# A change to a kernel

A Trainium2 kernel in Tile. Each change is traced through the code before it is run; then its result is given, and at the end why.

## The inputs

From the reference program:

~~~python
D_MODEL = 1024
BATCH = 1
SEQ = 1024
DEPTH = 1
CHUNK = 64
Q_BLOCK = 128
NORM_EPS = 1e-6
DA_HEADS = 4
DA_QK_DIM = 64
DA_V_DIM = 2 * DA_QK_DIM
DA_WIDTH = DA_HEADS * DA_V_DIM
ROPE_THETA = 500000.0
ROT_DIM = DA_QK_DIM // 4
ML_HEADS = 4
ML_DIM = 128
ML_WIDTH = ML_HEADS * ML_DIM
CONV_WIDTH = 4
MIX_WIDTH = DA_WIDTH + ML_WIDTH
D_FF = ((8 * D_MODEL // 3 + 255) // 256) * 256
DA_QK_COLS = DA_HEADS * 2 * DA_QK_DIM
IN_SIZES = (DA_QK_COLS, DA_QK_COLS, DA_WIDTH,
            ML_WIDTH, ML_WIDTH, ML_WIDTH, ML_WIDTH,
            ML_HEADS, ML_HEADS)
IN_WIDTH = sum(IN_SIZES)
kernel_name = "hybrid_diffattn_mlstm_block"
_drawn_inputs = setup_inputs
def setup_inputs(seed: int = 0) -> dict:
    key = jax.random.key(seed)
    ks = jax.random.split(key, 20)
    f32 = jnp.float32
    nrm = lambda k, shape, scale: jax.random.normal(k, shape, f32) * scale
    x = jax.random.normal(ks[0], (BATCH, SEQ, D_MODEL), f32)
    offset = jax.random.randint(ks[1], (BATCH, 1), 0, 64, dtype=jnp.int32) * CHUNK
    positions = offset + jnp.arange(SEQ, dtype=jnp.int32)[None, :]
    gate_b = jnp.stack([
        nrm(ks[2], (DEPTH, ML_HEADS), 0.1),
        jnp.broadcast_to(jnp.linspace(3.0, 6.0, ML_HEADS, dtype=f32), (DEPTH, ML_HEADS))
        + nrm(ks[3], (DEPTH, ML_HEADS), 0.01)], axis=1)
    return {
        "x": x,
        "positions": positions,
        "mix_norm_g": 1.0 + nrm(ks[4], (DEPTH, D_MODEL), 0.02),
        "w_in": nrm(ks[5], (DEPTH, D_MODEL, IN_WIDTH), D_MODEL ** -0.5),
        "da_lambda": nrm(ks[6], (DEPTH, 4, DA_QK_DIM), 0.1),
        "da_subln_g": 1.0 + nrm(ks[7], (DEPTH, DA_V_DIM), 0.02),
        "ml_conv_w": nrm(ks[8], (DEPTH, CONV_WIDTH, 2 * ML_WIDTH), CONV_WIDTH ** -0.5),
        "ml_conv_b": nrm(ks[9], (DEPTH, 2 * ML_WIDTH), 0.01),
        "ml_gate_b": gate_b,
        "ml_norm_g": 1.0 + nrm(ks[10], (DEPTH, ML_WIDTH), 0.02),
        "w_out": nrm(ks[11], (DEPTH, MIX_WIDTH, D_MODEL), MIX_WIDTH ** -0.5),
        "ffn_norm_g": 1.0 + nrm(ks[12], (DEPTH, D_MODEL), 0.02),
        "w_gate": nrm(ks[13], (DEPTH, D_MODEL, D_FF), D_MODEL ** -0.5),
        "w_up": nrm(ks[14], (DEPTH, D_MODEL, D_FF), D_MODEL ** -0.5),
        "w_down": nrm(ks[15], (DEPTH, D_FF, D_MODEL), D_FF ** -0.5),
        "final_norm_g": 1.0 + nrm(ks[16], (D_MODEL,), 0.02),
    }
def setup_inputs(seed=0):
    import zlib
    import numpy as np
    out = dict(_drawn_inputs(seed))
    spreads = {}
    factors = {'mix_norm_g': 2.697,
     'da_subln_g': 15.458,
     'ml_conv_b': 45.075,
     'ml_norm_g': 7.805,
     'ffn_norm_g': 4.541,
     'final_norm_g': 8.185}
    for name, (base, spread) in spreads.items():
        noise = np.random.default_rng([zlib.crc32(name.encode()), seed]).standard_normal(out[name].shape)
        drawn = base * np.exp(spread * noise) if base else spread * noise
        out[name] = __import__('jax').numpy.asarray(drawn.astype(out[name].dtype))
    for name, factor in factors.items():
        out[name] = (out[name] * factor).astype(out[name].dtype)
    return out
~~~

## The kernel

This version passes the check below. Parts that the changes do not touch are left out, as marked.

~~~python
from contextlib import ExitStack
import numpy as np
import concourse.bass as bass
import concourse.tile as tile
from concourse import mybir
from concourse.masks import make_identity
from concourse._compat import with_exitstack
F32 = mybir.dt.float32
F32R = mybir.dt.float32r
BF16 = mybir.dt.bfloat16
I32 = mybir.dt.int32
AF = mybir.ActivationFunctionType
ALU = mybir.AluOpType
AX = mybir.AxisListType
PSUM = bass.MemoryType.PSUM
DRAM = bass.MemoryType.DRAM
P = 128
S = 1024
NT = 8
KC = 8
FC = 22
EPS = 1e-6
NEG = -1e30
INV_FREQ = [float(v) for v in
            np.float32(500000.0) ** (-np.arange(0, 16, 2, dtype=np.float32) / np.float32(16))]
TWO_PI = (6.28125, 0.0019350051879882812, 3.019916050561733e-07)
MAGIC = 12582912.0
PI_CLAMP = 3.1415925
QK_DIM = 64 ** -0.5
ML_K = 0.5 * 128 ** -0.5
RING, RING_A, RING_F = 10, 5, 7
PB = 4
FILL = 0.36
TM0, TM1 = 6, 10
@with_exitstack
def block_kernel(ctx, tc, x, xT, pos, cols, gate_b, lam_in, w_vg, w_mo, w_m, w_qk, w_dv,
# ... lines 37 to 39 left out
    const = ctx.enter_context(tc.tile_pool(name="const", bufs=1))
    dram = ctx.enter_context(tc.tile_pool(name="dram", bufs=1, space=DRAM))
    qk_d = [[dram.tile([P, 512], F32, name=f"qk_d{p}_{t}") for t in range(NT)] for p in range(2)]
    mx_da = [dram.tile([P, 256], F32, name=f"mx_da{t}") for t in range(NT)]
    mx_db = [dram.tile([P, 256], F32, name=f"mx_db{t}") for t in range(NT)]
    mx_ml = dram.tile([P, NT, 512], F32, name="mx_ml")
    og_d = dram.tile([P, NT, 512], F32, name="og_d")
    g_d = [dram.tile([P, S], F32, name=f"g_d{f}") for f in range(FC)]
    x1_d = [dram.tile([P, S], F32, name=f"x1_d{t}") for t in range(NT)]
    h2_d = [dram.tile([P, 4, 512], F32, name=f"h2_d{a}") for a in range(2)]
    ident = const.tile([P, P], F32, name="ident")
    make_identity(nc, ident)
    colt = const.tile([P, 64], F32, name="colt")
# ... lines 53 to 56 left out
    mhalf = const.tile([P, NT], F32, name="mhalf")
    dve.memset(mhalf, -0.5)
    rstd = const.tile([P, NT], F32, name="rstd")
    rstdh = const.tile([P, NT], F32, name="rstdh")
    cosx = const.tile([P, NT, 8], F32, name="cosx")
    sinx = const.tile([P, NT, 8], F32, name="sinx")
    neglam = const.tile([P, 1], F32, name="neglam")
    def rsqrt_of(dst, src):
        pool.tensor_tensor(dst, src, mhalf[:, 0:src.shape[1]], op=ALU.pow)
    def split(hi, lo, src, eng=None):
        act.copy(hi, src)
        (eng or dve).tensor_sub(lo, src, hi.bitcast(F32))
    def split_scaled(hi, lo, src, scale):
        act.mul(hi, src, scale)
        dve.scalar_tensor_tensor(lo, src, scale, hi.bitcast(F32), op0=ALU.mult, op1=ALU.subtract)
    slots = ctx.enter_context(tc.tile_pool(name="slots", bufs=1, reuse_waits="tile"))
    ringa = ctx.enter_context(tc.tile_pool(name="ringa", bufs=RING_A, reuse_waits="tile"))
    ring_n = [0]
    def quads(name):
        return {(hl, kh, u): slots.tile([P, 4, 512], F32R, tag=f"{'AB'[u]}{hl}{kh}", name=f"{name}{hl}{kh}{u}")
                for u in range(2) for kh in range(2) for hl in range(2)}
    def ring_tile(ringb, n_all):
        i = ring_n[0] % n_all
        ring_n[0] += 1
        w = (ringa if i < RING_A else ringb).tile([P, 2, 512], F32R, tag="w", name="w")
        return w[:, 0], w[:, 1]
    def load_k(stage, ringb, src, n, k):
        st = stage.tile([P, n], F32, tag="wst", name="wst")
        sp.dma_start(st, src[:, k, :])
        h, l = (v[:, :n] for v in ring_tile(ringb, RING))
        split(h, l, st)
        return h, l
    def load_w(stage, ringb, src, n):
        return [load_k(stage, ringb, src, n, k) for k in range(KC)]
    def tok_k(ps, hT, t, w, k):
        ts = slice(t % 4 * P, (t % 4 + 1) * P)
        ah, al = (hT[hl, k // 4, t // 4][:, k % 4, ts] for hl in range(2))
        pe.matmul(ps, ah, w[k][0], start=(k == 0), stop=False)
        pe.matmul(ps, ah, w[k][1], start=False, stop=False)
        pe.matmul(ps, al, w[k][0], start=False, stop=(k == KC - 1))
    def token_major(ps, hT, t, w):
        for k in range(KC):
            tok_k(ps, hT, t, w, k)
            yield
    def chain(*gens):
        for g in gens:
            yield from g
    def drain(gen):
        for _ in gen:
            pass
    def mix(main, filler):
        due = 0.0
        for amount in main:
            due += amount
            while due >= 1.0:
                due -= 1.0
                if next(filler, 1) is not None:
                    due = 0.0
    U, L = slice(0, 64), slice(64, 128)
    def attention(pools, dv, finish, order, kbufs):
        big, work, psS, psT = pools
        kk_, qs, avs, lsums, pos_ = {}, {}, {}, {}, {}
        def prep(pr, i):
            if pr not in kk_:
                kk_[pr] = (big.tile([P, 2, S], F32R, name=f"k0_{pr}", tag="k0", bufs=kbufs),
                           big.tile([P, 2, S], F32R, name=f"k1_{pr}", tag="k1", bufs=kbufs))
            k0, k1 = kk_[pr]
            qk = work.tile([P, 512], F32, tag="qk", name="qk")
            sp.dma_start(qk, qk_d[pr][i])
            tp = psT.tile([P, 4, P], F32, tag="t", name="tqk")
            for j in range(4):
                pe.transpose(tp[:, j, :], qk[:, j * P:(j + 1) * P], ident)
            q0 = work.tile([P, 2, P], F32R, tag="q0", name="q0")
            q1 = work.tile([P, 2, P], F32R, tag="q1", name="q1")
            ql = work.tile([P, 2, P], F32R, tag="ql", name="ql")
            tq, tk = tp[:, 0:2, :], tp[:, 2:4, :]
            ts = slice(i * P, (i + 1) * P)
            act.copy(k0[U, :, ts], tk[U])
            act.copy(k1[L, :, ts], tk[L])
            act.copy(q0[U], tq[U])
            act.copy(q0[L], tq[U])
            act.copy(q1[U], tq[L])
            act.copy(q1[L], tq[L])
            dve.tensor_sub(k0[L, :, ts], tk[U], k0[U, :, ts].bitcast(F32))
            dve.tensor_sub(k1[U, :, ts], tk[L], k1[L, :, ts].bitcast(F32))
            dve.tensor_sub(ql[U], tq[U], q0[U].bitcast(F32))
            dve.tensor_sub(ql[L], tq[L], q1[L].bitcast(F32))
            qs[pr, i] = (q0, q1, ql)
            lsums[pr, i] = work.tile([P, 2, 2], F32, tag="lsum", name="lsum", bufs=4)
        def scores(pr, i, h):
# ... lines 147 to 153 left out
            for m in range(2):
                qm, km, hr = (q0, k0, U) if m == 0 else (q1, k1, L)
                s = psS.tile([P, 2, 512], F32, tag="s", name="s")
# ... lines 157 to 161 left out
                mx = work.tile([P, 1], F32, tag="mx", name="mx", bufs=4)
                sv = s[:, 0:nb, :n] if nb == 2 else s[:, 0, :n]
                dve.reduce_max(mx, sv, axis=AX.XY if nb == 2 else AX.X)
                nmx = work.tile([P, 1], F32, tag="nmx", name="nmx", bufs=4)
                dve.tensor_scalar_mul(nmx, mx, -QK_DIM)
                p = work.tile([P, S], F32, tag="p", name="p", bufs=PB)
# ... lines 168 to 170 left out
            rc = work.tile([P, 1], F32, tag="rc", name="rc", bufs=4)
            dve.reciprocal(rc, lsum[:, h, 1:2])
            c1 = work.tile([P, 1], F32, tag="c1", name="c1", bufs=4)
# ... lines 174 to 178 left out
        def transp(pr, i, h):
            av = avs.pop((pr, i, h))
            at = work.tile([P, NT, P], F32, tag="at", name="at", bufs=1)
            for j0 in range(0, i + 1, 4):
                j1 = min(j0 + 4, i + 1)
                tpa = psT.tile([P, 4, P], F32, tag="t", name="tat")
                for j in range(j0, j1):
                    pe.transpose(tpa[:, j - j0, :], av[:, j * P:(j + 1) * P], ident)
                act.copy(at[:, j0:j1, :], tpa[:, 0:j1 - j0, :])
            return at
        def values(pr, i, h, at):
            hh = 2 * pr + h
            po = psT.tile([P, 4, P], F32, tag="t", name="to")
            for j in range(i + 1):
                pe.matmul(po[:, 0, :], at[:, j, :], dv[:, j, hh * P:(hh + 1) * P],
                          start=(j == 0), stop=(j == i))
            ob = work.tile([P, P], F32, tag="ob", name="ob", bufs=4)
            dve.tensor_copy(ob, po[:, 0, :])
            pos_[pr, i, h] = ob
            if h == 0:
                return
            ssq = work.tile([P, 2], F32, tag="ssq", name="ssq")
            for h in range(2):
                junk = work.tile([P, P], BF16, tag="junk", name="junk")
                act.activation(junk, pos_[pr, i, h], AF.Square, accum_out=ssq[:, h:h + 1])
            l0 = lsums[pr, i][:, :, 0]
            l2 = work.tile([P, 2], F32, tag="l2", name="l2")
            dve.tensor_mul(l2, l0, l0)
            dve.tensor_scalar_mul(l2, l2, EPS)
            vv = work.tile([P, 2], F32, tag="vv", name="vv")
            dve.scalar_tensor_tensor(vv, ssq, 1.0 / P, l2, op0=ALU.mult, op1=ALU.add)
            ff = work.tile([P, 2], F32, tag="ff", name="ff")
            rsqrt_of(ff, vv)
            finish[pr](i, [pos_.pop((pr, i, h)) for h in range(2)], ff)
        prepped, last = set(), None
        def need(u):
            if u[:2] not in prepped:
                prepped.add(u[:2])
                with tc.high_priority():
                    prep(*u[:2])
        need(order[0])
        yield order[0], 0
        for x_, u in enumerate(order):
            with tc.high_priority():
                scores(*u)
            yield u, 0
            if x_ + 1 < len(order):
                need(order[x_ + 1])
            if last:
                with tc.high_priority():
                    at = transp(*last)
                yield u, 1
                with tc.high_priority():
                    values(*last, at)
            yield u, 2
            last = u
        with tc.high_priority():
            at = transp(*last)
        yield last, 1
        with tc.high_priority():
            values(*last, at)
    pman = ctx.enter_context(tc.manual_schedule(engines={pe.engine}))
    with ExitStack() as pa:
        hT = quads("hT")
        stage = pa.enter_context(tc.tile_pool(name="stage", bufs=3, reuse_waits="tile"))
        ring = pa.enter_context(tc.tile_pool(name="ringb", bufs=RING - RING_A, reuse_waits="tile"))
        def qk_tiles(pr, psd, work, w, tiles):
            for t in tiles:
                ps = psd.tile([P, 512], F32, tag="d", name="dqk")
                yield from token_major(ps, hT, t, w)
                qt = work.tile([P, 8, 64], F32, tag="qt", name="qt")
                act.mul(qt.rearrange("p a b -> p (a b)"), ps, rstd[:, t:t + 1])
                x1, x2 = qt[:, :, 0:8], qt[:, :, 8:16]
                cb_ = cosx[:, t].unsqueeze(1).broadcast_to([P, 8, 8])
                sb_ = sinx[:, t].unsqueeze(1).broadcast_to([P, 8, 8])
                r = [work.tile([P, 8, 8], F32, tag=f"r{u}", name=f"r{u}") for u in range(4)]
                dve.tensor_tensor(r[0], x1, cb_, op=ALU.mult)
                dve.tensor_tensor(r[1], x2, sb_, op=ALU.mult)
                dve.tensor_tensor(r[2], x2, cb_, op=ALU.mult)
                dve.tensor_tensor(r[3], x1, sb_, op=ALU.mult)
                dve.tensor_sub(x1, r[0], r[1])
                dve.tensor_add(x2, r[2], r[3])
                sp.dma_start(qk_d[pr][t], qt.rearrange("p a b -> p (a b)"))
        with ExitStack() as pm:
            big = pm.enter_context(tc.tile_pool(name="ml_big", bufs=1, side="right"))
            work = pm.enter_context(tc.tile_pool(name="ml_work", bufs=2, side="right"))
            psd = pm.enter_context(tc.tile_pool(name="psd", bufs=4, space=PSUM))
            psm = pm.enter_context(tc.tile_pool(name="psm", bufs=4, space=PSUM))
            ssq = big.tile([P, NT], F32, name="ssq")
            junk = big.tile([P, S], BF16, name="junk")
            po_, wo_ = [], []
            for t in range(NT):
                pool_, tg = (psd, "d") if t < 4 else (psm, "m")
                po_.append(pool_.tile([P, 512], F32, tag=tg, name=f"po{t}"))
            xtags = (("qkT0", 2), ("qkT1", 2), ("n2", 1), ("ogh", 1), ("qkT0", 2), ("qkT1", 2), ("acc", 1),
                     ("n2", 1))
            for k in range(KC):
                st = work.tile([P, S], F32, tag="z", name="xst")
# ... lines 277 to 286 left out
            for t in range(NT):
                xt = work.tile([P, S], F32, tag=xtags[t][0], name="xt", bufs=xtags[t][1])
# ... lines 289 to 296 left out
            for t in range(NT):
                og = work.tile([P, 512], F32, tag="qt", name="og")
                act.activation(og, po_[t], AF.Tanh, scale=rstdh[:, t:t + 1])
                sp.dma_start(og_d[:, t, :], og)
            V = big.tile([P, NT, 4, 129], F32, name="V")
            pool.memset(V[:, :, :, 128:129], 1.0)
            G = big.tile([P, 2, NT, 4], F32, name="G")
            gb = big.tile([P, 8], F32, name="gb")
            sp.dma_start(gb, gate_b.partition_broadcast(P))
            def vg_out(b, t, ps):
                act.mul(V[:, t, 2 * b:2 * b + 2, 0:P],
                        ps[:, 0:256].rearrange("p (h e) -> p h e", e=P), rstd[:, t:t + 1])
                dve.scalar_tensor_tensor(G[:, b, t, :], ps[:, 256:260], rstd[:, t:t + 1],
                                         gb[:, 4 * b:4 * b + 4], op0=ALU.mult, op1=ALU.add)
            for b_ in range(2):
                wv = load_w(stage, ring, w_vg[b_], 260)
                for t in range(NT):
                    ps = psd.tile([P, 512], F32, tag="d", name="dvg")
                    drain(token_major(ps[:, :260], hT, t, wv))
                    vg_out(b_, t, ps)
            pi = big.tile([P, NT], I32, name="pi")
            sp.dma_start(pi, pos)
            pf = big.tile([P, NT], F32, name="pf")
            dve.tensor_copy(pf, pi)
            ang = big.tile([P, NT, 8], F32, name="ang")
            for j in range(8):
                dve.tensor_scalar_mul(ang[:, :, j], pf, INV_FREQ[j])
            kk = big.tile([P, NT, 8], F32, name="kk")
# ... lines 325 to 333 left out
            lv = big.tile([P, 2, 2, 64], F32, name="lv")
            sp.dma_start(lv, lam_in.partition_broadcast(P))
            lp = big.tile([P, 2, 64], F32, name="lp")
            dve.tensor_mul(lp, lv[:, :, 0, :], lv[:, :, 1, :])
            ls = big.tile([P, 2], F32, name="ls")
            dve.reduce_sum(ls, lp, axis=AX.X)
            le = big.tile([P, 2], F32, name="le")
# ... lines 341 to 345 left out
            ones = big.tile([P, P], F32, name="ones")
            pool.memset(ones, 1.0)
            maskb = big.tile([P, 4, P], BF16, name="maskb")
# ... lines 349 to 351 left out
            identb = big.tile([P, P], BF16, name="identb")
            dve.tensor_copy(identb, ident)
            e127 = big.tile([P, P], F32, name="e127")
            pool.affine_select(e127, ones, pattern=[[0, P]], compare_op=ALU.is_equal,
                               fill=0.0, base=-127, channel_multiplier=1)
            sel = work.tile([36, 4, P], F32, tag="w", name="sel")
# ... lines 358 to 362 left out
            selr = big.tile([36, 4, P], F32R, name="selr")
            dve.tensor_copy(selr, sel)
            rbc = big.tile([P, S], F32, name="rbc")
            mhl = big.tile([36, NT * P], F32R, name="mhl")
            gcol = big.tile([P, 3, NT, 4], F32, name="gcol")
            acol, mcol, bcol = gcol[:, 0], gcol[:, 1], gcol[:, 2]
            wi = big.tile([P, NT, 4], F32, name="wi")
            dec = big.tile([P, NT, 4], F32, name="dec")
            wk = big.tile([P, NT, 4], F32, name="wk")
            enm = big.tile([P, NT, 4], F32, name="enm")
            def gates():
                for hf in range(2):
                    pr_ = psm.tile([P, 512], F32, tag="m", name="rb")
                    dg = work.tile([P, 4, P], F32, tag="kt", name="dg")
# ... lines 377 to 382 left out
                lfp = big.tile([P, NT * 4], F32, name="lfp")
                fx = G[:, 1].rearrange("p c h -> p (c h)")
                ee = big.tile([P, NT * 4], F32, name="ee")
                z1 = big.tile([P, NT * 4], F32, name="z1")
                z2 = big.tile([P, NT * 4], F32, name="z2")
# ... lines 388 to 400 left out
                irow = work.tile([4, NT, P], F32, tag="n2", name="irow", bufs=1)
                frow = work.tile([4, NT, P], F32, tag="ogh", name="frow", bufs=1)
                lf3 = lfp.rearrange("p (c h) -> p c h", h=4)
                for src, dst in ((G[:, 0], irow), (lf3, frow)):
                    for hf in range(2):
                        tp = psm.tile([P, 512], F32, tag="m", name="tg")
# ... lines 407 to 410 left out
                rst = work.tile([4, NT, P], F32, tag="acc", name="rst", bufs=1)
                dve.memset(rst, 1.0)
                dve.memset(rst[:, :, 0:1], 0.0)
                brow = work.tile([4, NT, P], F32, tag="z", name="brow")
# ... lines 415 to 421 left out
                zr = work.tile([36, NT * P], F32, tag="z", name="zr")
# ... lines 423 to 428 left out
                tcol = psm.tile([P, 512], F32, tag="m", name="tcol")
# ... lines 430 to 435 left out
                pl = psm.tile([P, 512], F32, tag="m", name="pl")
                pe.matmul(pl[:, 0:64], e127, gcol[:, 1:3].rearrange("p q c h -> p (q c h)"),
                          start=True, stop=True)
                last = big.tile([P, 2, NT, 4], F32, name="last")
                dve.tensor_copy(last.rearrange("p q c h -> p (q c h)"), pl[:, 0:64])
                mpv = big.tile([P, NT, 4], F32, name="mpv")
# ... lines 442 to 454 left out
            def qk_head(h, w):
                out_ = []
                for j in range(2):
                    pss = [psd.tile([P, 512], F32, tag="d", name=f"dm{u}") for u in range(2)]
# ... lines 459 to 468 left out
                    z = work.tile([P, S + 3], F32, tag="z", name="z")
# ... lines 470 to 474 left out
                    acc = work.tile([P, S], F32, tag="acc", name="acc", bufs=1)
# ... lines 476 to 481 left out
                    qT_ = work.tile([P, S], F32, tag=f"qkT{j}", name=f"qkT{j}")
# ... lines 483 to 485 left out
            def ml_scores(h, g, qT, kT):
                gs = slice(g * 512, (g + 1) * 512)
                nm = psm.tile([P, 512], F32, tag="m", name="nm")
                pe.matmul(nm, selr[:, h, :], mhl[:, gs], start=True, stop=False)
                pe.matmul(nm, identb, maskb.rearrange("p c t -> p (c t)"), start=False, stop=True)
                w = work.tile([P, 4, P], F32, tag="w", name="w")
# ... lines 492 to 495 left out
                pK = psm.tile([P, 512], F32, tag="m", name="pK")
                pS = psm.tile([P, 512], F32, tag="m", name="pS")
# ... lines 498 to 503 left out
                kt = work.tile([P, 4, P], F32, tag="kt", name="kt")
                dve.tensor_tensor(kt, pK.rearrange("p (c t) -> p c t", t=P),
                                  wk[:, g * 4:g * 4 + 4, h:h + 1].broadcast_to([P, 4, P]), op=ALU.mult)
                sc = work.tile([P, 4, P], F32, tag="sc", name="sc")
# ... lines 508 to 510 left out
            def ml_chunk(h, cc, qT, kt, sc, n2, Cp):
# ... lines 512 to 514 left out
                if cc < NT - 1:
                    pU = psm.tile([P, 512], F32, tag="m", name="pU")
                    pe.matmul(pU[:, 0:129], kt[:, c, :], V[:, cc, h, :], start=True, stop=True)
                    Cn = work.tile([P, 129], F32, tag="C", name="C", bufs=3)
# ... lines 519 to 523 left out
                if cc > 0:
                    pI = psm.tile([P, 512], F32, tag="m", name="pI")
                    pe.matmul(pI[:, 0:129], qT[:, cs], Cp, start=True, stop=True)
                    tmp = work.tile([P, 129], F32, tag="tmp", name="tmp")
                    act.mul(tmp, pI[:, 0:129], wi[:, cc, h:h + 1])
                pN = psm.tile([P, 512], F32, tag="m", name="pN")
# ... lines 530 to 535 left out
            def mlstm(h, r):
                qT, kT = mqk.pop(h)
                n2 = work.tile([P, NT, 129], F32, tag="n2", name="n2", bufs=1)
# ... lines 539 to 547 left out
                sq8 = work.tile([P, NT], F32, tag="sq8", name="sq8")
                for c in range(NT):
                    act.activation(junk[:, 0:P], n2[:, c, 0:P], AF.Square, accum_out=sq8[:, c:c + 1])
                den = work.tile([P, NT], F32, tag="den", name="den")
# ... lines 552 to 556 left out
                fh = work.tile([P, NT], F32, tag="fh", name="fh")
                rsqrt_of(fh, den)
                ogh = work.tile([P, NT, P], F32, tag="ogh", name="ogh", bufs=1)
# ... lines 560 to 573 left out
            for h in range(2):
                f_ = qk_tiles(0, psd, work, wq, range(4 * h, 4 * h + 4))
                mix(mlstm(h + 2, 32 / 12), f_)
                drain(f_)
        pq = ctx.enter_context(ExitStack())
        dvp = pq.enter_context(tc.tile_pool(name="dvp", bufs=1, side="right", reuse_waits="tile"))
        dv = dvp.tile([P, NT, 512], F32, name="dv")
        big = pq.enter_context(tc.tile_pool(name="at_big", bufs=1, side="right", reuse_waits="tile"))
        work = pq.enter_context(tc.tile_pool(name="at_work", bufs=2, side="right", reuse_waits="tile"))
        pps = ctx.enter_context(ExitStack())
        psd = pps.enter_context(tc.tile_pool(name="psd2", bufs=2, space=PSUM, reuse_waits="tile"))
        psS = pq.enter_context(tc.tile_pool(name="psS", bufs=2, space=PSUM, reuse_waits="tile"))
        psT = pq.enter_context(tc.tile_pool(name="psT", bufs=2, space=PSUM, reuse_waits="tile"))
        qkw = pa.enter_context(tc.tile_pool(name="qkw", bufs=2, reuse_waits="tile"))
        def dv_tiles(w, tiles):
            for t in tiles:
                ps = psd.tile([P, 512], F32, tag="d", name="ddv")
                yield from token_major(ps, hT, t, w)
                act.mul(dv[:, t, :], ps, rstd[:, t:t + 1])
        ready, waiting = [], []
        def finish0(i, po, ff):
            mt = work.tile([P, 2, P], F32, tag="mt0", name="mt0", bufs=1)
            for h in range(2):
                dve.tensor_scalar_mul(mt[:, h, :], po[h], ff[:, h:h + 1])
            sp.dma_start(mx_da[i], mt.rearrange("p h e -> p (h e)"))
        def finish1(i, po, ff):
            mt = work.tile([P, 2, P], F32, tag="mt0", name="mt1", bufs=1)
            for h in range(2):
                dve.tensor_scalar_mul(mt[:, h, :], po[h], ff[:, h:h + 1])
            sp.dma_start(mx_db[i], mt.rearrange("p h e -> p (h e)"))
            waiting.append(i)
        order = [(p, i, h) for p in range(2) for i in range(NT) for h in range(2)]
        head, tail = order[:12], order[12:]
        late = [(0, 6, 0), (0, 6, 1), (0, 7, 0), (1, 0, 0), (0, 7, 1), (1, 0, 1)]
        rest = [u for u in order if u[0] == 1 and u not in late]
        order = order[:12] + late + rest
        steps = attention((big, work, psS, psT), dv, (finish0, finish1), order, 2)
        wd = load_w(stage, ring, w_dv, 512)
        drain(dv_tiles(wd, range(0, 2)))
        wo = {}
        def load_wo(u):
            for kh in range(2):
                for hl in range(2):
                    wo[hl, kh, u] = slots.tile([P, 4, 512], F32R, tag=f"{'AB'[u]}{hl}{kh}", name="wo")
            for k in (4, 5, 6, 7, 0, 1, 2, 3):
                st = stage.tile([P, 512], F32, tag="wst", name="wost")
                sp.dma_start(st, w_out[:, k, u * 512:(u + 1) * 512])
                split_scaled(wo[0, k // 4, u][:, k % 4], wo[1, k // 4, u][:, k % 4], st, gwo[:, k:k + 1])
        def late_fill():
            yield from dv_tiles(wd, range(2, NT))
            wq1 = load_w(stage, ring, w_qk[1], 512)
            yield from qk_tiles(1, psd, qkw, wq1, range(0, 4))
            load_wo(0)
            yield from qk_tiles(1, psd, qkw, wq1, range(4, NT))
            load_wo(1)
        f_ = late_fill()
        due, done = 0.0, False
        while not done:
            u, st = next(steps)
            due += FILL * (u[1] + 3)
            while due >= 1.0 and not done:
                due -= 1.0
                done = next(f_, 1) is not None
    h2p = ctx.enter_context(tc.tile_pool(name="h2p", bufs=1, reuse_waits="tile"))
    h2r = [h2p.tile([P, 4, 512], F32, name=f"h2r{g}", tag=f"h2r{g}") for g in range(2)]
    b12, b22 = h2r
    pb = ctx.enter_context(ExitStack())
    bw = pb.enter_context(tc.tile_pool(name="b_work", bufs=2, reuse_waits="tile"))
    H, hst, late_c = {}, [], []
    def t_slices(c):
        cs = slice(c * P, (c + 1) * P)
        p1, p2 = b12[:, :, cs], b22[:, :, cs]
        tt = bw.tile([P, 4, P], F32, tag="tt", name="tt", bufs=1)
        dve.tensor_sub(tt, p1, hst[0][:, :, cs])
        split(H["t1"][0][:, :, cs], H["t1"][1][:, :, cs], tt)
        dve.tensor_sub(p1, p2, p1)
        split(H["t3"][0][:, :, cs], H["t3"][1][:, :, cs], p1)
        split(H["b22"][0][:, :, cs], H["b22"][1][:, :, cs], p2)
    def t_sums(cs):
        pool.tensor_tensor(hst[0][:, :, cs], hst[0][:, :, cs], b12[:, :, cs], op=ALU.add)
        pool.tensor_tensor(hst[1][:, :, cs], hst[1][:, :, cs], hst[0][:, :, cs], op=ALU.subtract)
    def h2_out(i, h2, ps_tile):
        for g in range(2):
            tp = ps_tile()
            for j in range(4):
                pe.transpose(tp[:, j, :], h2[:, (4 * g + j) * P:(4 * g + j + 1) * P], ident)
            if i < 4:
                dst = bw.tile([P, 4, P], F32, tag="tt", name="ht", bufs=1)
            else:
                dst = h2r[g][:, :, (i - 4) * P:(i - 3) * P]
            if g == 0:
                dve.tensor_tensor(dst, tp, gffn[:, 0:4].unsqueeze(2).broadcast_to([P, 4, P]), op=ALU.mult)
            else:
                for j in range(4):
                    act.mul(dst[:, j], tp[:, j], gffn[:, 4 + j:5 + j])
            if i < 4:
                sp.dma_start(h2_d[g][:, :, i * P:(i + 1) * P], dst)
        if i >= 4:
            if hst:
                t_slices(i - 4)
            else:
                late_c.append(i - 4)
    def d_tile():
        return psd.tile([P, 4, P], F32, tag="d", name="td")
    def out_proj():
        prev = nxt = None
        def load(i):
            mt = bw.tile([P, 8, P], F32, tag="mt", name="mt", bufs=1)
            mf = mt.rearrange("p h e -> p (h e)")
            sp.dma_start(mf[:, 0:256], mx_da[i])
            sp.dma_start(mf[:, 256:512], mx_db[i])
            sp.dma_start(mf[:, 512:1024], mx_ml[:, i, :])
            x1 = bw.tile([P, S], F32, tag="x1", name="x1")
            sp.dma_start(x1, x[i * P:(i + 1) * P, :])
            return [i, x1, mt, {}, 0]
        def poll():
            nonlocal nxt
            if nxt is None:
                if ready:
                    nxt = load(ready.pop(0))
                return
            nxt[4] += 1
            if nxt[4] in (TM0, TM1):
                g = 1 if nxt[4] == TM0 else 0
                tp = d_tile()
                for j in range(4):
                    pe.transpose(tp[:, j, :], nxt[2][:, 4 * g + j, :], ident)
                nxt[3][g] = [v.rearrange("p (j e) -> p j e", e=P) for v in ring_tile(None, RING_A)]
                split(*nxt[3][g], tp)
        while True:
            poll()
            if nxt is None or nxt[4] < TM1:
                yield 0 if nxt is None else None
                continue
            (i, x1, _, mm, _), nxt = nxt, None
            for u in range(2):
                us = slice(u * 512, (u + 1) * 512)
                ps = psd.tile([P, 512], F32, tag="d", name="dwo")
                for n_, k in enumerate((4, 5, 6, 7, 0, 1, 2, 3)):
                    mh, ml = (v[:, k % 4, :] for v in mm[k // 4])
                    wh, wl = (wo[hl, k // 4, u][:, k % 4] for hl in range(2))
                    pe.matmul(ps, mh, wh, start=(n_ == 0), stop=False)
                    pe.matmul(ps, mh, wl, start=False, stop=False)
                    pe.matmul(ps, ml, wh, start=False, stop=(n_ == KC - 1))
                    poll()
                    if n_ == KC - 1:
                        dve.tensor_add(x1[:, us], ps, x1[:, us])
                    yield
                if u == 0 and prev:
                    h2_out(*prev, d_tile)
                    prev = None
                if u == 0 and i == NT - 1:
                    for n, g in (("b11", 0), ("b21", 1)):
                        H[n] = [slots.tile([P, 4, 512], F32R, tag=f"A{hl}{g}", name=n) for hl in range(2)]
                        for q in range(4):
                            split(H[n][0][:, q], H[n][1][:, q], hst[g][:, q])
                    t_sums(slice(0, 384))
            ssq = bw.tile([P, 1], F32, tag="ssq2", name="ssq2")
            sp.dma_start(x1_d[i], x1)
            h2 = bw.tile([P, S], F32, tag="h2", name="h2", bufs=1)
            act.activation(h2, x1, AF.Square, accum_out=ssq)
            dve.tensor_scalar(ssq, ssq, 1.0 / S, EPS, op0=ALU.mult, op1=ALU.add)
            rs = bw.tile([P, 1], F32, tag="rs", name="rs")
            rsqrt_of(rs, ssq)
            dve.tensor_scalar_mul(h2, x1, rs)
            prev = (i, h2)
            if i == NT - 1:
                out_last.append(prev)
                return
    out_last = []
    f_ = out_proj()
    for u, st in steps:
        if st == 0:
            ready += waiting
            waiting.clear()
        due += FILL * (u[1] + 3)
        while due >= 1.0:
            due -= 1.0
            if next(f_) == 0:
                due = 0.0
    ready += waiting
    pq.close()
    wst = ctx.enter_context(tc.tile_pool(name="wst", bufs=2, side="right", reuse_waits="tile"))
    phb = ExitStack()
    hpb = phb.enter_context(tc.tile_pool(name="hpb", bufs=1, side="right", reuse_waits="tile"))
    for n in ("t1", "t3", "b22"):
        H[n] = [hpb.tile([P, 4, 512], F32R, name=f"{n}{hl}") for hl in range(2)]
    phs = ExitStack()
    hs = phs.enter_context(tc.tile_pool(name="hst", bufs=1, side="right", reuse_waits="tile"))
    for g in range(2):
        hst.append(hs.tile([P, 4, 512], F32, name=f"hst{g}"))
        sp.dma_start(hst[g], h2_d[g])
    for c in late_c:
        t_slices(c)
    drain(f_)
    pps.close()
    psg = ctx.enter_context(tc.tile_pool(name="psg", bufs=2, space=PSUM, reuse_waits="tile"))
    def mul12(ps, w, h, first):
        for k in range(4):
            ks = slice(k * P, (k + 1) * P)
            sk = dict(skip_group_check=not first)
            pe.matmul(ps, w[0][:, ks], h[0][:, k, :], start=first and k == 0, stop=False, **sk)
            pe.matmul(ps, w[0][:, ks], h[1][:, k, :], start=False, stop=False, **sk)
            pe.matmul(ps, w[1][:, ks], h[0][:, k, :], start=False, stop=k == 3, **sk)
    ringc = None
    def wsplit(src):
        h, l = ring_tile(ringc, RING_F if ringc else RING_A)
        split(h, l, src)
        return h, l
    sgs = {}
    def bank(q):
        return psg.tile([P, 512], F32, tag=f"g{q}", name=f"g{q}")
    def unit(j, m, seq):
        st = wst.tile([P, 4, 512], F32, tag="st", name="st")
        sp.dma_start(st, w_gu[j, m])
        a11, a12, a21, a22 = (st[:, q] for q in range(4))
        s1 = s2 = u2 = u3 = c22 = c21 = None
        bk = {}
        for step in seq:
            if step == 1:
                bk[0] = bank(0)
                mul12(bk[0], wsplit(a11), H["b11"], True)
            elif step == 5:
                s1 = fw[0].tile([P, 512], F32, tag="s1", name="s1")
                dve.tensor_add(s1, a21, a22)
                bk[3] = bank(3)
                mul12(bk[3], wsplit(s1), H["t1"], True)
            elif step == 6:
                s2 = fw[0].tile([P, 512], F32, tag="s2", name="s2")
                dve.tensor_sub(s2, s1, a11)
                bk[1] = bank(1)
                mul12(bk[1], wsplit(s2), H["t2"], True)
                dve.tensor_add(u2, u2, bk[1])
            elif step == 7:
                dve.tensor_sub(a11, a11, a21)
                bk[2] = bank(2)
                mul12(bk[2], wsplit(a11), H["t3"], True)
                u3 = fw[0].tile([P, 512], F32, tag="u3", name="u3")
                dve.tensor_add(u3, u2, bk[2])
                c22 = u3
                dve.tensor_add(c22, u3, bk[3])
            elif step == 2:
                mul12(bk[0], wsplit(a12), H["b21"], False)
            elif step == 4:
                mul12(bk[2], wsplit(a22), H["t4"], False)
                c21 = fw[0].tile([P, 512], F32, tag="c21", name="c21")
                dve.tensor_add(c21, u2, bk[2])
            elif step == 3:
                dve.tensor_sub(s2, a12, s2)
                mul12(bk[3], wsplit(s2), H["b22"], False)
                dve.tensor_add(u2, u2, bk[3])
            if step == 1:
                yield
                u2 = fw[0].tile([P, 512], F32, tag="u2", name="u2")
                act.copy(u2, bk[0])
            else:
                yield
        res = (bk[0], u2, c21, c22)
        if m == 0:
            sg = h2p.tile([P, 4, 512], F32, tag=f"h2r{j % 2}", name="sg")
            for q, c in enumerate(res):
                act.activation(sg[:, q], c, AF.Tanh, scale=0.5)
                dve.scalar_tensor_tensor(sg[:, q], sg[:, q], 1.0, c, op0=ALU.add, op1=ALU.mult)
            sgs[j] = sg
        else:
            sg = sgs.pop(j)
            for q, c in enumerate(res):
                dve.tensor_mul(sg[:, q], sg[:, q], c)
                sp.dma_start(g_d[2 * j + q // 2][:, (q % 2) * 512:(q % 2 + 1) * 512], sg[:, q])
    seq0 = (1, 2, 5, 6, 7, 4, 3)
    fw = []
    two = [unit(0, m, seq0) for m in range(2)]
    for u in two:
        next(u)
    h2_out(*out_last[0], lambda: psg.tile([P, 4, P], F32, tag="g3", name="th2l"))
    t_sums(slice(384, 512))
    for n, g in (("t2", 0), ("t4", 1)):
        H[n] = [slots.tile([P, 4, 512], F32R, tag=f"B{hl}{g}", name=n) for hl in range(2)]
        for q in range(4):
            split(H[n][0][:, q], H[n][1][:, q], hst[g][:, q])
    phs.close()
    pb.close()
    pfw = ctx
    fw.append(pfw.enter_context(tc.tile_pool(name="f_work", bufs=2, reuse_waits="tile")))
    ringc = pfw.enter_context(tc.tile_pool(name="ringc", bufs=RING_F - RING_A, reuse_waits="tile"))
    for _ in range(len(seq0)):
        for u in two:
            next(u, None)
    for j in range(1, FC // 2):
        for m in range(2):
            drain(unit(j, m, (1, 5, 6, 7, 2, 4, 3)))
    phb.close()
    f2 = ctx.enter_context(tc.tile_pool(name="f2", bufs=1, side="right", reuse_waits="tile"))
    fg = f2.tile([P, S], F32, name="fg")
    sp.dma_start(fg, fng.partition_broadcast(P))
    for hf in range(2):
        ys = [[psg.tile([P, 512], F32, tag=f"g{t}", name=f"y{t}{c}") for c in range(2)] for t in range(4)]
        xs = []
        for t in range(4):
            xs.append(f2.tile([P, S], F32, tag=f"xs{t}", name=f"xs{t}"))
            sp.dma_start(xs[t], x1_d[hf * 4 + t])
        def load_f(f):
            ws = wst.tile([P, 4, 512], F32, tag="st", name="ws")
            sp.dma_start(ws[:, 0:2].rearrange("p a b -> p (a b)"), w_dn[f])
            sp.dma_start(ws[:, 2], g_d[f][:, hf * 512:(hf + 1) * 512])
            tg = ("A{}0", "B{}0", "A{}1", "B{}1")[f % 4]
            h, l = (slots.tile([P, 4, 512], F32R, tag=tg.format(hl), name="fhl") for hl in range(2))
            for q in range(2):
                split_scaled(h[:, q], l[:, q], ws[:, q], 0.5)
            split(h[:, 2], l[:, 2], ws[:, 2])
            return h, l
        def mm_f(f, t, rr, cs):
            h, l = rr
            tt = slice(t * P, (t + 1) * P)
            gh, gl = h[:, 2, tt], l[:, 2, tt]
            for c in cs:
                pe.matmul(ys[t][c], gh, h[:, c], start=f == 0, stop=False)
                pe.matmul(ys[t][c], gh, l[:, c], start=False, stop=False)
            for c in cs:
                pe.matmul(ys[t][c], gl, h[:, c], start=False, stop=f == FC - 1)
        for f in range(FC - 4):
            rr = load_f(f)
            for t in range(4):
                mm_f(f, t, rr, (0, 1))
        rrs = [load_f(f) for f in range(FC - 4, FC)]
        for t in range(4):
            yt = xs[t]
            ssq = f2.tile([P, 2], F32, tag="ssq", name="ssqf", bufs=2)
            jk = f2.tile([P, S], BF16, tag="jk", name="jk", bufs=2)
            for c in range(2):
                for n_, rr in enumerate(rrs):
                    mm_f(FC - 4 + n_, t, rr, (c,))
                cs = slice(c * 512, (c + 1) * 512)
                dve.tensor_add(yt[:, cs], yt[:, cs], ys[t][c])
                act.activation(jk[:, cs], yt[:, cs], AF.Square, accum_out=ssq[:, c:c + 1])
                dve.tensor_mul(yt[:, cs], yt[:, cs], fg[:, cs])
            s2 = f2.tile([P, 1], F32, tag="s2", name="s2f", bufs=2)
            dve.tensor_scalar(s2, ssq[:, 0:1], ssq[:, 1:2], 1.0 / S, op0=ALU.add, op1=ALU.mult)
            dve.tensor_scalar_add(s2, s2, EPS)
            rf = f2.tile([P, 1], F32, tag="rf", name="rf", bufs=2)
            rsqrt_of(rf, s2)
            i = hf * 4 + t
            act.mul(yt[:, 0:512], yt[:, 0:512], rf)
            sp.dma_start(out[i * P:(i + 1) * P, 0:512], yt[:, 0:512])
            dve.tensor_scalar_mul(yt[:, 512:S], yt[:, 512:S], rf)
            sp.dma_start(out[i * P:(i + 1) * P, 512:S], yt[:, 512:S])
_OUT_SHAPE = (1024, 1024)
def _chunks(w):
    k, n = w.shape
    return w.reshape(k // P, P, n).transpose(1, 0, 2)
# ... lines 924 to 933 left out
    dq, dk, dv, mq, mk, mv, mo = (wc[:, :, i * 512:(i + 1) * 512] for i in range(7))
# ... lines 935 to 956 left out
def kernel(**inputs):
# ... lines 958 to 961 left out
    for name, v in _layout(**inputs).items():
        v = np.ascontiguousarray(v)
        arrays[f"in_{name}"] = v
        args.append(nc.dram_tensor(f"in_{name}", v.shape, mybir.dt.from_np(v.dtype),
                                   kind="ExternalInput").ap())
    args.append(nc.dram_tensor("out_0", _OUT_SHAPE, F32, kind="ExternalOutput").ap())
# ... lines 968 to 972 left out
~~~

## The check

Each version is built for the chip and then run in the instruction-level simulator with its race detector on. The run must end, and the outputs must be finite and agree with the reference within bounds. A version can fail by a data race, a semaphore race, a deadlock, NaN or inf, wrong values, a read of memory that it has not written, or a refusal by the build. The simulator fills memory that was never written with NaN and refuses most reads of bytes that still belong to an earlier tile. Tile gives a tile its slot at its first write; tiles of one tag take their slots in the order in which the code first writes them, while other ready work may be reordered; a deadlock over slots is found when the kernel is built. The race detector takes semaphore waits and drains, with what follows from them, as order. Queue order serves between TensorE's matmuls and transposes, except in the row-tile case below; on another engine it does not order a compute instruction's write after an earlier compute instruction's read, whatever the distance. It also counts as data races, when nothing orders them, two engines on one PSUM bank and 32-partition quadrant, reads included; two matmuls from different row tiles of one tiling mode into one bank and quadrant; and two Pool instructions in which different Q7 cores both read or both write the same 16 partitions, the cores being counted from each operand's start partition. A wait on an engine's compute instruction covers its earlier compute instructions. Most reads of SBUF or PSUM bytes last written under another tensor's name are refused, padding included.

## Change 1, to the kernel above

~~~diff
--- before.py
+++ after.py
@@ -31,7 +31,9 @@
 RING, RING_A, RING_F = 10, 5, 7
 PB = 4
 FILL = 0.36
-TM0, TM1 = 6, 10
+TM0, TM1, TH = 6, 10, 3
+ORDER = ((0, 0), (0, 1), (0, 2), (0, 3), (0, 4), (1, 0), (0, 5), (1, 1), (1, 2), (0, 6), (1, 3), (0, 7),
+         (1, 4), (1, 5), (1, 6), (1, 7))
 @with_exitstack
 def block_kernel(ctx, tc, x, xT, pos, cols, gate_b, lam_in, w_vg, w_mo, w_m, w_qk, w_dv,
                  w_out, w_gu, w_dn, fng, out):
@@ -113,7 +115,7 @@
                 if next(filler, 1) is not None:
                     due = 0.0
     U, L = slice(0, 64), slice(64, 128)
-    def attention(pools, dv, finish, order, kbufs):
+    def attention(pools, dv, finish, order, kbufs, ensure):
         big, work, psS, psT = pools
         kk_, qs, avs, lsums, pos_ = {}, {}, {}, {}, {}
         def prep(pr, i):
@@ -214,6 +216,7 @@
         def need(u):
             if u[:2] not in prepped:
                 prepped.add(u[:2])
+                ensure("qk", u)
                 with tc.high_priority():
                     prep(*u[:2])
         need(order[0])
@@ -228,6 +231,7 @@
                 with tc.high_priority():
                     at = transp(*last)
                 yield u, 1
+                ensure("dv", last)
                 with tc.high_priority():
                     values(*last, at)
             yield u, 2
@@ -590,6 +594,7 @@
                 ps = psd.tile([P, 512], F32, tag="d", name="ddv")
                 yield from token_major(ps, hT, t, w)
                 act.mul(dv[:, t, :], ps, rstd[:, t:t + 1])
+                made["dv"] = t + 1
         ready, waiting = [], []
         def finish0(i, po, ff):
             mt = work.tile([P, 2, P], F32, tag="mt0", name="mt0", bufs=1)
@@ -602,14 +607,17 @@
                 dve.tensor_scalar_mul(mt[:, h, :], po[h], ff[:, h:h + 1])
             sp.dma_start(mx_db[i], mt.rearrange("p h e -> p (h e)"))
             waiting.append(i)
-        order = [(p, i, h) for p in range(2) for i in range(NT) for h in range(2)]
-        head, tail = order[:12], order[12:]
-        late = [(0, 6, 0), (0, 6, 1), (0, 7, 0), (1, 0, 0), (0, 7, 1), (1, 0, 1)]
-        rest = [u for u in order if u[0] == 1 and u not in late]
-        order = order[:12] + late + rest
-        steps = attention((big, work, psS, psT), dv, (finish0, finish1), order, 2)
+        order = [(p, i, h) for p, i in ORDER for h in range(2)]
+        made = {"qk": 0, "dv": 0}
+        def ensure(kind, u):
+            while (kind == "dv" or u[0]) and made[kind] <= u[1]:
+                next(f_)
+        steps = attention((big, work, psS, psT), dv, (finish0, finish1), order, 2, ensure)
         wd = load_w(stage, ring, w_dv, 512)
-        drain(dv_tiles(wd, range(0, 2)))
+        next(steps)
+        drain(dv_tiles(wd, range(0, 1)))
+        next(steps)
+        drain(dv_tiles(wd, range(1, 2)))
         wo = {}
         def load_wo(u):
             for kh in range(2):
@@ -622,10 +630,11 @@
         def late_fill():
             yield from dv_tiles(wd, range(2, NT))
             wq1 = load_w(stage, ring, w_qk[1], 512)
-            yield from qk_tiles(1, psd, qkw, wq1, range(0, 4))
-            load_wo(0)
-            yield from qk_tiles(1, psd, qkw, wq1, range(4, NT))
-            load_wo(1)
+            for t in range(NT):
+                yield from qk_tiles(1, psd, qkw, wq1, (t,))
+                made["qk"] = t + 1
+                if t % 4 == 3:
+                    load_wo(t // 4)
         f_ = late_fill()
         due, done = 0.0, False
         while not done:
@@ -639,7 +648,7 @@
     b12, b22 = h2r
     pb = ctx.enter_context(ExitStack())
     bw = pb.enter_context(tc.tile_pool(name="b_work", bufs=2, reuse_waits="tile"))
-    H, hst, late_c = {}, [], []
+    H, hst, late_c, td_pool = {}, [], [], [psd]
     def t_slices(c):
         cs = slice(c * P, (c + 1) * P)
         p1, p2 = b12[:, :, cs], b22[:, :, cs]
@@ -674,7 +683,7 @@
             else:
                 late_c.append(i - 4)
     def d_tile():
-        return psd.tile([P, 4, P], F32, tag="d", name="td")
+        return td_pool[0].tile([P, 4, P], F32, tag="d", name="td")
     def out_proj():
         prev = nxt = None
         def load(i):
@@ -717,25 +726,30 @@
                     pe.matmul(ps, ml, wh, start=False, stop=(n_ == KC - 1))
                     poll()
                     if n_ == KC - 1:
-                        dve.tensor_add(x1[:, us], ps, x1[:, us])
+                        with tc.high_priority():
+                            dve.tensor_add(x1[:, us], ps, x1[:, us])
+                    if n_ == TH and u == 1 and prev:
+                        h2_out(*prev, d_tile)
+                        prev = None
+                        if i == NT - 1:
+                            t_sums(slice(256, 384))
                     yield
-                if u == 0 and prev:
-                    h2_out(*prev, d_tile)
-                    prev = None
                 if u == 0 and i == NT - 1:
                     for n, g in (("b11", 0), ("b21", 1)):
                         H[n] = [slots.tile([P, 4, 512], F32R, tag=f"A{hl}{g}", name=n) for hl in range(2)]
                         for q in range(4):
                             split(H[n][0][:, q], H[n][1][:, q], hst[g][:, q])
-                    t_sums(slice(0, 384))
+                    for c in range(2):
+                        t_sums(slice(c * P, (c + 1) * P))
             ssq = bw.tile([P, 1], F32, tag="ssq2", name="ssq2")
             sp.dma_start(x1_d[i], x1)
-            h2 = bw.tile([P, S], F32, tag="h2", name="h2", bufs=1)
-            act.activation(h2, x1, AF.Square, accum_out=ssq)
-            dve.tensor_scalar(ssq, ssq, 1.0 / S, EPS, op0=ALU.mult, op1=ALU.add)
-            rs = bw.tile([P, 1], F32, tag="rs", name="rs")
-            rsqrt_of(rs, ssq)
-            dve.tensor_scalar_mul(h2, x1, rs)
+            with tc.high_priority():
+                h2 = bw.tile([P, S], F32, tag="h2", name="h2", bufs=1)
+                act.activation(h2, x1, AF.Square, accum_out=ssq)
+                dve.tensor_scalar(ssq, ssq, 1.0 / S, EPS, op0=ALU.mult, op1=ALU.add)
+                rs = bw.tile([P, 1], F32, tag="rs", name="rs")
+                rsqrt_of(rs, ssq)
+                dve.tensor_scalar_mul(h2, x1, rs)
             prev = (i, h2)
             if i == NT - 1:
                 out_last.append(prev)
@@ -753,6 +767,8 @@
                 due = 0.0
     ready += waiting
     pq.close()
+    px = ExitStack()
+    td_pool[0] = px.enter_context(tc.tile_pool(name="psx", bufs=2, space=PSUM, reuse_waits="tile"))
     wst = ctx.enter_context(tc.tile_pool(name="wst", bufs=2, side="right", reuse_waits="tile"))
     phb = ExitStack()
     hpb = phb.enter_context(tc.tile_pool(name="hpb", bufs=1, side="right", reuse_waits="tile"))
@@ -766,6 +782,7 @@
     for c in late_c:
         t_slices(c)
     drain(f_)
+    px.close()
     pps.close()
     psg = ctx.enter_context(tc.tile_pool(name="psg", bufs=2, space=PSUM, reuse_waits="tile"))
     def mul12(ps, w, h, first):
@@ -787,7 +804,7 @@
         st = wst.tile([P, 4, 512], F32, tag="st", name="st")
         sp.dma_start(st, w_gu[j, m])
         a11, a12, a21, a22 = (st[:, q] for q in range(4))
-        s1 = s2 = u2 = u3 = c22 = c21 = None
+        s1 = u2 = u3 = c22 = c21 = None
         bk = {}
         for step in seq:
             if step == 1:
@@ -799,10 +816,9 @@
                 bk[3] = bank(3)
                 mul12(bk[3], wsplit(s1), H["t1"], True)
             elif step == 6:
-                s2 = fw[0].tile([P, 512], F32, tag="s2", name="s2")
-                dve.tensor_sub(s2, s1, a11)
+                dve.tensor_sub(s1, s1, a11)
                 bk[1] = bank(1)
-                mul12(bk[1], wsplit(s2), H["t2"], True)
+                mul12(bk[1], wsplit(s1), H["t2"], True)
                 dve.tensor_add(u2, u2, bk[1])
             elif step == 7:
                 dve.tensor_sub(a11, a11, a21)
@@ -819,8 +835,8 @@
                 c21 = fw[0].tile([P, 512], F32, tag="c21", name="c21")
                 dve.tensor_add(c21, u2, bk[2])
             elif step == 3:
-                dve.tensor_sub(s2, a12, s2)
-                mul12(bk[3], wsplit(s2), H["b22"], False)
+                dve.tensor_sub(s1, a12, s1)
+                mul12(bk[3], wsplit(s1), H["b22"], False)
                 dve.tensor_add(u2, u2, bk[3])
             if step == 1:
                 yield
@@ -845,17 +861,19 @@
     two = [unit(0, m, seq0) for m in range(2)]
     for u in two:
         next(u)
-    h2_out(*out_last[0], lambda: psg.tile([P, 4, P], F32, tag="g3", name="th2l"))
+    with tc.high_priority():
+        h2_out(*out_last[0], lambda: psg.tile([P, 4, P], F32, tag="g3", name="th2l"))
+    pb.close()
+    fw.append(ctx.enter_context(tc.tile_pool(name="f_work", bufs=2, reuse_waits="tile")))
+    ringc = ctx.enter_context(tc.tile_pool(name="ringc", bufs=RING_F - RING_A, reuse_waits="tile"))
+    for u in two:
+        next(u)
     t_sums(slice(384, 512))
     for n, g in (("t2", 0), ("t4", 1)):
         H[n] = [slots.tile([P, 4, 512], F32R, tag=f"B{hl}{g}", name=n) for hl in range(2)]
         for q in range(4):
             split(H[n][0][:, q], H[n][1][:, q], hst[g][:, q])
     phs.close()
-    pb.close()
-    pfw = ctx
-    fw.append(pfw.enter_context(tc.tile_pool(name="f_work", bufs=2, reuse_waits="tile")))
-    ringc = pfw.enter_context(tc.tile_pool(name="ringc", bufs=RING_F - RING_A, reuse_waits="tile"))
     for _ in range(len(seq0)):
         for u in two:
             next(u, None)
@@ -891,18 +909,19 @@
                 pe.matmul(ys[t][c], gh, l[:, c], start=False, stop=False)
             for c in cs:
                 pe.matmul(ys[t][c], gl, h[:, c], start=False, stop=f == FC - 1)
-        for f in range(FC - 4):
+        n_last = 2 + hf
+        for f in range(FC - n_last):
             rr = load_f(f)
             for t in range(4):
                 mm_f(f, t, rr, (0, 1))
-        rrs = [load_f(f) for f in range(FC - 4, FC)]
+        rrs = [load_f(f) for f in range(FC - n_last, FC)]
         for t in range(4):
             yt = xs[t]
             ssq = f2.tile([P, 2], F32, tag="ssq", name="ssqf", bufs=2)
             jk = f2.tile([P, S], BF16, tag="jk", name="jk", bufs=2)
             for c in range(2):
                 for n_, rr in enumerate(rrs):
-                    mm_f(FC - 4 + n_, t, rr, (c,))
+                    mm_f(FC - n_last + n_, t, rr, (c,))
                 cs = slice(c * 512, (c + 1) * 512)
                 dve.tensor_add(yt[:, cs], yt[:, cs], ys[t][c])
                 act.activation(jk[:, cs], yt[:, cs], AF.Square, accum_out=ssq[:, c:c + 1])
~~~

### Trace

1. Hunks in order.
 - Constants: `TH = 3` and `ORDER` are new.
 - `attention` gains `ensure`, called in `need` and before `values`.
 - `dv_tiles` sets `made["dv"]`. The unit order is new, and two `next(steps)` interleave with dv tiles 0 and 1.
 - `late_fill` yields per qk tile; `load_wo` comes after t=3 and t=7.
 - `d_tile` goes through `td_pool`.
 - `out_proj`: `h2_out` moves to u=1, n_=3; `t_sums` is cut up; some work becomes high priority.
 - PSUM pool `psx` is new (2 banks, tag d).
 - `unit`: s2 folds into s1.
 - `pb.close()`, `f_work` and `ringc` come earlier, and each of the two units gets an early second `next`.
 - The last phase uses `n_last = 2 + hf`.

2. Are values read before dv is made? `ensure("dv", last)` loops `while made[kind] <= u[1]`. The first `next(steps)` only preps (0,0) and the second only does scores(0,0,0). Values(0,0,0) comes in unit (0,0,1), when made["dv"] is 2. Values(0,2,0) needs dv 3, which takes 9 pulls; about 18 have been made. The final `values(*last)` has no ensure, but it runs after late_fill has ended. Closed.

3. Can `next(f_)` inside `ensure` raise StopIteration? late_fill has 6·8+8·8 = 112 yields and ends on pull 113. That pull also sets made["qk"]=8, so an ensure for (1,7) before the end would break the generator. The rate is 3·0.36·(i+3) per unit: (0,0) leaves 4.3 after the two outside steps, then the totals are 13.0, 23.8, 36.7 through (0,3). During (0,4,1), at 46.8, prep(1,0) needs made["qk"]=1, which is pull 57, so ensure forces about 10. At (0,5,1) the count is about 80 against 65 needed; at (1,1,1) 91 against 73. It ends in (0,6,0) inside the main loop by `next(f_, 1)`. After that made is 8 for both kinds and `ensure` never pulls from out_proj. Closed.

4. Is the new ORDER consistent? Within each pair i rises, so k columns below i are written. (0,i) always precedes (1,i), so `mx_da[i]` exists when finish1 adds i. k0/k1 have 2 bufs for 2 pairs. q0/q1/ql are used in scores (partly left out) and prepped one tile ahead with 2 bufs. lsum has 4 bufs and ob 4, with at most three and two live. The ready list remains 0,1,2,...; 0 to 2 have accumulated when out_proj starts.

5. Does `load_wo` overwrite a live hT? load_wo(0) writes the A tags after t=3; tiles 4 to 7 read B. Same points as before.

6. `h2_out` moved later: is `h2_d` complete when `sp.dma_start(hst[g], h2_d[g])` is traced? That needs h2_out(3), now in tile 4 at u=1, n_=3. Count pulls of out_proj: tile 0 loads at call 1 and starts at 11, tile 1 at 27, tile 2 at 43, tile 3 at 59. Tile 4 becomes ready at (1,5,1), about 71 tokens; it loads there and starts near 81, so h2_out(3) is near call 92. Tokens to the end: 9.7, 22.7, 44.3, 59.4, 76.7, 96.2, 117.8, 121. 92 lies well before 121, and None yields do not reset due. All of h2_d is written.

7. t_slices and t_sums. h2_out(4) happens near 111, before hst exists, so late_c=[0] and it is replayed before `drain(f_)`. h2_out(5) and then tile 7's u=0 end follow in the drain, so t_sums of columns 0:256 has both t_slices. Then h2_out(6) runs t_slices(2), followed by t_sums(256:384). The b11/b21 splits precede every t_sums, and t_slices(2) reads untouched columns of hst[0]. The last slice follows h2_out(7). The algebra is unchanged.

8. PSUM slots: ps of u=1 is open while h2_out takes two `d` tiles from psd (bufs=2). ps of u=0 is freed by its add, which PE does not hold up. td g0 takes that slot, is drained by DVE, and g1 takes it again. This rests on slots coming from a free pool, not strict rotation; then no cycle. The transposes use another bank, so the open group's written bits are untouched. h2 (bufs=1) is rewritten only after these transposes.

9. psx: pq has closed, freeing six banks; psd2's 2 plus 2 fit. It closes before psd2 and before psg takes 8. `td_pool[0]` is read at each call, so no tile is asked of a closed pool.

10. SBUF now that f_work and ringc overlap hst. In bytes: slots 8·8192=65536; ringa 5·4096=20480; h2p 16384; f_work with s1,u2,u3,c21 at 2·2048 each 16384; ringc 8192; wst 16384; hpb 6·8192=49152; hst 16384. Total 208896. Printed const: 512+256+32+32+32+256+256+32=1408, giving 210304. The Trainium skill's SBUF page leaves about 208 KiB, 212992, after the descriptor scratch. Roughly 2,500 bytes remain for const lines 53 to 56, which are left out. Dropping tag s2 (4096) is what makes it fit; what those four lines add is unseen, though large tiles there are unlikely. pb is on the left stack and phs on the right, so the closing order is legal by side.

11. Does the earlier `pb.close()` cut a live tile? h2_out(7) has already traced its use of h2 and of tt; t_sums uses none of bw. f_work and ringc wait for those releases. These depend on PE transposes earlier in PE order than the two step-2 matmuls. No cycle.

12. The early second `next(u)`: it resumes after step 1, does `u2 = fw[0].tile`, copies bk[0], then step 2 with a12 and H["b21"]. fw[0] and b21 exist; t2 and t4 are first used at steps 6 and 4, after they are built. Remaining pulls are 5 yields plus the end = 6, within 7. m=0 ends before m=1 in a pass, so `sgs.pop` finds its entry.

13. s1 in place: step 6 writes s1−a11 after wsplit read s1; step 7 changes a11 later; step 3 gives a12−s1, as the old s2. In both sequences 5 precedes 6 precedes 3. Two units live, two bufs. The reads in split are tracked, so the overwrite waits.

14. Last phase: hf=0 loops f 0..19 then 20,21; hf=1 loops 0..18 then 19,20,21. `mm_f(FC - n_last + n_)` gives exactly those, and stop falls at 21. At most 3 of 4 tag pairs are held.

15. High priority: the adds and h2 chain keep their data dependencies, and PE is in manual order. Pool's t_sums pieces are disjoint columns on equal partitions.

16. Weighing: no fault found. The riskiest new access is the hst load from h2_d, closed by the count 92 against 121. The tightest space is 210304 plus unseen lines. A pass is the forecast, with doubts over space and the slot policy.

Verdict before the run: it passes the check (chance of passing: 83 in 100).

### Result

The version passed the check.

## Why change 1 passed

A near version produced NaN or inf:

~~~text
NonfiniteError: qk_d1_0_68 has 65536 nan elements, 100%
~~~

From that version to this one:

~~~diff
--- before.py
+++ after.py
@@ -116,5 +116,5 @@
                     due = 0.0
     U, L = slice(0, 64), slice(64, 128)
-    def attention(pools, dv, finish, order, kbufs):
+    def attention(pools, dv, finish, order, kbufs, ensure):
         big, work, psS, psT = pools
         kk_, qs, avs, lsums, pos_ = {}, {}, {}, {}, {}
@@ -217,4 +217,5 @@
             if u[:2] not in prepped:
                 prepped.add(u[:2])
+                ensure("qk", u)
                 with tc.high_priority():
                     prep(*u[:2])
@@ -231,4 +232,5 @@
                     at = transp(*last)
                 yield u, 1
+                ensure("dv", last)
                 with tc.high_priority():
                     values(*last, at)
@@ -593,4 +595,5 @@
                 yield from token_major(ps, hT, t, w)
                 act.mul(dv[:, t, :], ps, rstd[:, t:t + 1])
+                made["dv"] = t + 1
         ready, waiting = [], []
         def finish0(i, po, ff):
@@ -606,5 +609,9 @@
             waiting.append(i)
         order = [(p, i, h) for p, i in ORDER for h in range(2)]
-        steps = attention((big, work, psS, psT), dv, (finish0, finish1), order, 2)
+        made = {"qk": 0, "dv": 0}
+        def ensure(kind, u):
+            while (kind == "dv" or u[0]) and made[kind] <= u[1]:
+                next(f_)
+        steps = attention((big, work, psS, psT), dv, (finish0, finish1), order, 2, ensure)
         wd = load_w(stage, ring, w_dv, 512)
         next(steps)
@@ -624,8 +631,9 @@
             yield from dv_tiles(wd, range(2, NT))
             wq1 = load_w(stage, ring, w_qk[1], 512)
-            yield from qk_tiles(1, psd, qkw, wq1, range(0, 4))
-            load_wo(0)
-            yield from qk_tiles(1, psd, qkw, wq1, range(4, NT))
-            load_wo(1)
+            for t in range(NT):
+                yield from qk_tiles(1, psd, qkw, wq1, (t,))
+                made["qk"] = t + 1
+                if t % 4 == 3:
+                    load_wo(t // 4)
         f_ = late_fill()
         due, done = 0.0, False
@@ -724,4 +732,6 @@
                         h2_out(*prev, d_tile)
                         prev = None
+                        if i == NT - 1:
+                            t_sums(slice(256, 384))
                     yield
                 if u == 0 and i == NT - 1:
@@ -730,5 +740,5 @@
                         for q in range(4):
                             split(H[n][0][:, q], H[n][1][:, q], hst[g][:, q])
-                    for c in range(3):
+                    for c in range(2):
                         t_sums(slice(c * P, (c + 1) * P))
             ssq = bw.tile([P, 1], F32, tag="ssq2", name="ssq2")
~~~

The new `ORDER` puts (1, 0) straight after (0, 4), so `prep(1, 0)`, which reads `qk_d[1][0]`, is traced inside unit (0, 4, 1). The tokens then total 1.08 + 3.24 + 8.64 + 10.80 + 12.96 + 7.56 + 2.52 = 46.80, so `late_fill` has been pulled 46 times. It spends 48 yields on dv tiles 2 to 7 and 8 more on qk tile 0. The store `sp.dma_start(qk_d[pr][t], ...)` is traced only on pull 57.

`ensure("qk", u)` stands before `prep` and makes the missing 11 pulls, because `made["qk"] = t + 1` follows each tile. Later pair-1 tiles find their data already made.

The near version has this order but no `ensure`. It traces the load of `qk_d[1][0]` before any write of it, and a dependency tracker cannot order a read behind a write that comes later in the code. Its message, `qk_d1_0_68 has 65536 nan elements, 100%`, names that tile, and 128 × 512 = 65536 is all of it.

The deciding rule comes from the check's text: memory never written holds NaN. In the older kernel (1, 0, 0) came only after (0, 7, 0), late enough for the filler to have written the tile.

On a chip. No chip run of this version is shown, and a pass in the simulator leaves that open.

The trace in hindsight. The forecast was right. Step 3 decided it, by comparing the pulls made with the pulls each `prep` needs.

Small miscounts:
- Step 2, "about 18 have been made": `values(0, 2, 0)` is traced in unit (0, 2, 1) at 21.96 tokens, so 21.
- Step 3, "forces about 10": 57 − 46 = 11.
- Step 3, "at (1,1,1) 91 against 73": 81.36 tokens plus 11 forced gives 92.
- Step 6, "117.8, 121": the first loop ends in (0, 6, 0) with `due` at 2.76, which carries over, so 120.48 and 124.08. Call 92 still comes earlier.

Step 8 rested on a guess about slot policy and step 10 on left-out const lines. The pass settles that both build.

To carry over. When a change reorders consumers whose inputs come from an interleaved generator, count the generator's pulls at each consumer's first read against the pull that traces the write. If the count falls short, look for a line that forces the producer first.
